# A change to a kernel

A Trainium2 kernel in raw Bass. Each change is traced through the code before it is run; then its result is given, and at the end why.

## The inputs

From the reference program:

~~~python
D_MODEL = 1024
BATCH = 1
SEQ = 1024
DEPTH = 1
D_MIX = 2 * D_MODEL
D_CONV = D_MIX // 2
D_LRU = D_MIX - D_CONV
CONV_GROUPS = 8
LRU_HEADS = 8
LRU_HEAD_DIM = D_LRU // LRU_HEADS
CONV_KERNEL = 31
SHORT_CONV = 4
LRU_C = 8.0
D_IN = 3 * D_CONV + 2 * D_LRU
EPS = 1e-6
GRID_W = 64
CTX_LEN = 256
N_MIXERS = 2
M_HEADS = 4
M_DV = D_MODEL // M_HEADS
M_DK = M_DV // 2
M_CHUNK = 128
M_PROJ = 2 * M_HEADS * M_DK + 2 * M_HEADS * M_DV + 4 * M_HEADS
F_GROUPS = 8
F_GROUP_DIM = D_MODEL // F_GROUPS
FFN_DIM = 2816
CONV_W = 3
_drawn_inputs = setup_inputs
def setup_inputs(seed=0):
    out = dict(first_inputs(seed))
    for name, value in second_inputs(seed + 1).items():
        if name != "x":
            out[name + "_2"] = value
    return out
def setup_inputs(seed=0):
    import zlib
    import numpy as np
    out = dict(_drawn_inputs(seed))
    spreads = {}
    factors = {'dw_b': 3.961,
     'cln_b': 6.651,
     'pw2_b': 3.675,
     'br': 8.0,
     'bi': 5.924,
     'ffn_conv_b_2': 7.823}
    for name, (base, spread) in spreads.items():
        noise = np.random.default_rng([zlib.crc32(name.encode()), seed]).standard_normal(out[name].shape)
        drawn = base * np.exp(spread * noise) if base else spread * noise
        out[name] = __import__('jax').numpy.asarray(drawn.astype(out[name].dtype))
    for name, factor in factors.items():
        out[name] = (out[name] * factor).astype(out[name].dtype)
    return out
~~~

## The kernel

This version passes the check below. Parts that the changes do not touch are left out, as marked.

~~~python
from contextlib import ExitStack
import concourse.bass as bass
from concourse import mybir
F32 = mybir.dt.float32
F32R = mybir.dt.float32r
ALU = mybir.AluOpType
ACT = mybir.ActivationFunctionType
ds = bass.ds
P = 128
EPS = 1e-6
BIG = 1e30
GRID = 64
def block_pair_kernel(nc, A, out):
    x, ctx = A["x"][0], A["ctx_2"][0]
    SEQ, D = x.shape
    CTX = ctx.shape[0]
    KD = D // P
    NT = SEQ // P
# ... lines 19 to 23 left out
    HEADS, DK, DV = 4, P, D // 4
    ALL = CTX + SEQ
    NCH = ALL // P
    HQ = HEADS * DK
    MP = A["m_in_w_2"].shape[2]
# ... lines 29 to 33 left out
    ada_w, m_in_w, m_out_w = A["ada_w_2"][0], A["m_in_w_2"][0], A["m_out_w_2"][0]
# ... lines 35 to 42 left out
    proj_d = dram("proj_d", [MP, ALL])
# ... lines 44 to 69 left out
    place("m_in_b", vec(A["m_in_b_2"][0][0:GATE_ROW]), GATE_ROW // P)
# ... lines 71 to 73 left out
    with ExitStack() as ctxs:
# ... lines 75 to 79 left out
        shared = {}
        def share(total, *events):
            at_count = 0
            for name, n in events:
                shared[name] = (total, at_count)
# ... lines 85 to 93 stand in the diff
            share(f"{a}_then_{b}", (a, n), (b, 0))
        share("pool_stage", ("msum_zero", 1), ("pads_zero", 1))
        def ev(name):
            name = shared.get(name, (name, 0))[0]
            if name not in sems:
                sems[name] = sem(name)
            return sems[name]
# ... lines 101 to 104 left out
        def at(name, n):
            return ev(name), n + (1 if name in BEGIN_AT_ONE else shared.get(name, (name, 0))[1])
        XH = sb("XH", [P, KD, SEQ], F32R)
        XL = sb("XL", [P, KD, SEQ], F32R)
        XCH = sb("XCH", [P, KD, CTX], F32R)
        XCL = sb("XCL", [P, KD, CTX], F32R)
# ... lines 111 to 113 left out
        B1 = sb("B1", [P, KD, SEQ])
        B2 = sb("B2", [P, KD, SEQ])
# ... lines 116 to 121 left out
        ident = sb("ident", [P, P])
# ... lines 123 to 127 left out
        SC = sb("SC", [P, 9, KD])
        eps = sb("eps", [P, 1])
        ones = sb("ones", [P, 1])
        small = sb("small", [P, 6, 16])
# ... lines 132 to 137 left out
        PS = [ctxs.enter_context(nc.psum_tensor(f"PS{b}", [P, SEQ], F32)) for b in range(4)]
        lxpad = SCR[:, VP:VP + LP]
        T = [SCR[:, 0:SEQ], SCR[:, VP:VP + SEQ]] + [SCR[:, VP + LP + SEQ * n:VP + LP + SEQ * (n + 1)] for n in range(5)]
        LS = T[0][:, 0:5 * 2 * HEADS * ALL // P].rearrange("p (q w) -> p q w", q=5)
        b2 = B2[:].rearrange("p k t -> p (k t)")
        b1 = B1[:].rearrange("p k t -> p (k t)")
        ls_t, sg_t, vc_t, th_t, cs_t = (b2[:, n * D:(n + 1) * D] for n in range(3, 8))
        ada_t = b2[:, 0:3 * D].rearrange("p (k n) -> p k n", k=KD)
# ... lines 146 to 151 left out
        late_acc = b1[:, 2 * ALL:2 * ALL + LATE * HALF]
        xsH = XCH[:].rearrange("p k t -> p (k t)")[:, 0:SEQ]
        xsL = XCL[:].rearrange("p k t -> p (k t)")[:, 0:SEQ]
        PIECE = 4 * P
        PIECES = 3 * D // PIECE
        mod_in = [B1[:, 4 * h:4 * h + 4, :].rearrange("p a (b n) -> p (a b) n", n=PIECE) for h in range(2)]
        MOD_PS = PS[2][:, SEQ // 2:SEQ // 2 + 3 * KD]
        LATE_PS = PS[2][:, SEQ // 2:SEQ // 2 + LATE * BLOCKS]
# ... lines 160 to 165 stand in the diff
        def act_tile(n):
            return B1[:, n, :] if n < KD else act_in_t[n % 4]
        def pcol(name, k=0):
            return PV[:, ds(k + col[name], 1)]
        def pvec(name, n):
            return PV[:, col[name]:col[name] + n]
        RF, RI, RB, RM, RZ, RO = (b2[0:36, ALL * n:ALL * (n + 1)] for n in range(6))
        UN = [b1[0:36, ALL * n:ALL * (n + 1)] for n in range(2, 6)] + [RB]
        stage = [b1[:, ALL * n:ALL * (n + 1)] for n in range(2)]
        RQ = [RI, RF, RO, RZ, RM]
        M = []
        for d, flat in enumerate((b1, b2)):
# ... lines 178 to 183 left out
            loaded = [("q", HQ, HEADS), ("k", HQ, HEADS), ("v", D, D // P), ("U", HQ, HEADS), ("M", HQ, HEADS)]
            n_loaded = sum(n for _, n, _ in loaded)
            m["slots"] = []
            for slot, (buf, off) in enumerate(((flat, 0), (SCR, d * n_loaded))):
# ... lines 188 to 204 left out
        hi_done, lo_done, unit_used = sem("hi_done"), sem("lo_done"), sem("unit_used")
        taken = [sem("psum_taken0"), sem("psum_taken1")]
        gates_in = ev("gate_weights_landed")
        class Product:
            unit, tile = 0, 0
            def __init__(self, n, units=None, tiles=None):
                self.U, self.T, self.n = Product.unit, Product.tile, n
                Product.unit += units or n
                Product.tile += tiles or n
                self.end = Product.unit + 2
        L1 = Product(KD, 6 * KD, 6 * KD)
# ... lines 216 to 226 left out
            return 2 * KD + 4 * i + 1
        def cs_unit(i):
            return 2 * KD + 4 * i + 2
        def gate_unit(i):
# ... lines 231 to 236 stand in the diff
        STORES = [(1 + Gx.n - n + 1) // 2 for n in range(2)]
        G5 = Product(KD)
        G6 = Product(2 * KF)
        down = [(k, min(KD, KF - k)) for k in range(0, KF, KD)]
        G7 = [Product(KD) for _ in down]
        LAST_UNIT = Product.unit
        def cols_of(w, k0, kc, c):
            return w[k0 * P:(k0 + kc) * P, :].rearrange("(k p) n -> p k n", p=P)[:, :, ds(c, P)]
# ... lines 245 to 257 left out
            def link(self, ins):
                self.sig(ins)
                self.wait()
        def bc(a, n):
            return a.rearrange("p (h o) -> p h o", o=1).to_broadcast([a.shape[0], a.shape[1], n])
        def recurrence(eng, prepare, heads, step=None, steps=0):
# ... lines 264 to 286 left out
        def _(sp):
            def unit(U, slot, src, kc=KD):
                sp.wait_ge(lo_done, U + 1)
                sp.dma_start(raw[slot][:, 0:kc, :], src).then_inc(landed[slot], 16)
            for name in BEGIN_AT_ONE:
                sp.sem_inc(ev(name), 1)
            sp.wait_ge(*at("stage_zero", 1))
# ... lines 294 to 296 left out
            sp.wait_ge(*at("rms", 1))
            for q in range(PIECES):
# ... lines 299 to 301 left out
                if q == 1:
                    sp.wait_ge(*at("xT_sb", NT))
                    sp.dma_start(xT_d.rearrange("(k p) t -> p k t", p=P), B2[:]).then_inc(ev("xT_out"), 16)
# ... lines 305 to 325 left out
            sp.dma_start(ctxT_d.rearrange("(k p) t -> p k t", p=P),
                         SCR[:, VP:VP + 2 * SEQ].rearrange("p (k t) -> p k t", k=KD)).then_inc(ev("ctxT_out"), 16)
# ... lines 328 to 369 left out
            with sp.Fori(0, KD // 2) as i:
                for s in range(2):
                    unit(G2.U + 2 * i + s, s, cols_of(pw2_w, 0, KD, 2 * P * i + s * P))
                    cs_load(2 * i + s, s, i)
            for s in range(2):
                unit(G3.U + s, s, cols_of(w_out, 0, KD, s * P))
# ... lines 376 to 382 left out
            with sp.Fori(0, KD // 2 - 1) as i:
                for s in range(2):
                    unit(G3.U + 2 + 2 * i + s, s, cols_of(w_out, 0, KD, 2 * P * i + (2 + s) * P))
                    sp.wait_ge(*at(f"res_free{s}", i + 1))
                    sp.dma_start(T[s], xT_d[ds(2 * P * i + (2 + s) * P, P), :]).then_inc(ev(f"res_in{s}"), 16)
            def proj_unit(t, s):
                unit(GxG.U + t, (GxG.U + s) % 2, cols_of(m_in_w, 0, KD, MP - P if isinstance(t, int) and t == 0 else t * P + -P))
            def proj_store(t, s, ctx=False):
                sp.wait_ge(*at("proj_sb", t + 1))
                c0 = 0 if ctx else CTX
# ... lines 393 to 399 stand in the diff
                sp.wait_ge(*at("x2_sb", k + 2))
                sp.dma_start(x2_d.rearrange("(k p) t -> p k t", p=P)[:, k:k + 2, :], B2[:, k:k + 2, :]).then_inc(ev("x2_out"), 16)
            W = ALL // 16
            sp.wait_ge(*at("proj_out0", 16))
            for d in range(2):
# ... lines 405 to 410 stand in the diff
            for t in range(4, 6):
                proj_unit(t, t % 2)
                proj_store(t - 2, t % 2)
            sp.wait_ge(*at("lf_sb", 1))
# ... lines 415 to 418 left out
            for t in range(6, Q_TILES + 3):
                proj_unit(t, t % 2)
                proj_store(t - 2, t % 2)
            def rows_store():
                sp.wait_ge(*at("rows_sb", 1))
                for q, (f, b) in enumerate(zip(RQ, UN)):
                    for d, r in enumerate((f[0:HEADS, :], b[32:32 + HEADS, :])):
# ... lines 426 to 430 left out
                if h >= 2:
                    sp.wait_ge(*at("late_summed", h - 1))
                c = HALF * (EARLY + h)
                sp.dma_start(late_t[h % 2], ada_w.rearrange("(k p) n -> p k n", p=P)[:, :, c:c + HALF]).then_inc(ev(f"late_in{h % 2}"), 16)
# ... lines 435 to 441 stand in the diff
                    late_load(h)
                    h += 1
            assert h == LATE
            for t in range(Gx.n - 1, Gx.n + 1):
                unit(GxG.U + t + 2, (GxG.U + t) % 2, cols_of(m_out_w, 0, KD, (t - Gx.n + 1) * P))
                proj_store(t, t % 2)
# ... lines 448 to 453 left out
            def chunk_load(n, d, slot, outputs=True):
                m = M[d]["slots"][slot]
                if not isinstance(n, int) or n >= 2:
                    sp.wait_ge(*at(f"chunk_free{d}", n + -1))
                c = chunk_of(n, d) * P
                r0 = 0 if outputs else HQ
                sp.dma_start(m["qkv" if outputs else "kv"],
                             proj_d[r0:2 * HQ + D, :].rearrange("(h p) t -> p h t", p=P)[:, :, ds(c, P)]).then_inc(ev(f"chunk_in{d}{slot}"), 16)
                r = NCOL + 2 * HEADS * d
                sp.dma_start(m["UM"], rows_d[r:r + 2 * HEADS, ds(c, P)].rearrange("(o h) t -> o h t", o=1)
                             .to_broadcast([P, 2 * HEADS, P])).then_inc(ev(f"chunk_in{d}{slot}"), 16)
# ... lines 465 to 536 left out
        def _(pool):
# ... lines 538 to 542 left out
            pool.sem_inc(lo_done, 2)
            nc.gpsimd.memset(ident[:], 0.0).then_inc(step.sem, 1)
            nc.gpsimd.memset(avg[:], 1.0 / D).then_inc(step.sem, 1)
            nc.gpsimd.memset(mask[0][:], 0.0).then_inc(step.sem, 1)
            nc.gpsimd.memset(mask[1][:], 0.0).then_inc(step.sem, 1)
            nc.gpsimd.memset(eps[:], EPS).then_inc(step.sem, 1)
# ... lines 549 to 597 left out
            def low_tiles(g, n=None):
                n = n or g.n
                if n >= 2:
                    with pool.Fori(0, n // 2) as i:
                        for s in range(2):
                            low(g.U + 1 + 2 * i + s, (g.U + 1 + s) % 2)
                if n % 2:
                    low(g.U + n, (g.U + n) % 2)
# ... lines 606 to 610 left out
            low_tiles(G1b)
            low_tiles(G2)
            pool.wait_ge(*at("xl_G2", KD))
            nc.gpsimd.memset(T[4], 0.0).then_inc(ev("ssq_ok"), 1)
            nc.gpsimd.memset(T[6], 0.0).then_inc(ev("ssq_ok"), 1)
            def x1_sums(i, n=2):
                for s in range(2):
# ... lines 618 to 620 left out
                    pool.wait_ge(*at("sq_ok", 2 * i + s + 1))
                    pool.wait_ge(*at("ssq_ok", 2 * (2 * i + s) + 2))
                    tt(T[4], T[4], T[3], ALU.add).then_inc(ev("ssq_ok"), 1)
                    tt(T[6], T[6], T[5], ALU.add).then_inc(ev("ssq_ok"), 1)
            x1_sums(0)
# ... lines 626 to 631 stand in the diff
                m = M[d]["slots"][slot]
                pool.wait_ge(*at("w_ok", 2 * j + (2 * NC + d + 1)))
                pool.wait_ge(*at("dc_ps", HEADS * 2 * j + HEADS * (2 * NC + d - 1)))
                tt(M[d]["q2"], m["q"], m["U"], ALU.mult).then_inc(ev("q2_ok"), 1)
            with pool.Fori(0, NT // 2) as i:
# ... lines 637 to 639 left out
            def read_low(c, s):
# ... lines 641 to 644 left out
                pool.sem_inc(ev(f"low_sb{s}"), 1)
            low(G5.U + 1, (G5.U + 1) % 2)
            with pool.Fori(0, NT // 2 - 1) as i:
# ... lines 648 to 687 left out
        def _(act):
            step = Chain(act, "act_step")
            f = nc.scalar.activation
            def high(U, slot, kc=KD):
                act.wait_ge(landed[slot], U // 2 * 16 + 16)
                act.wait_ge(unit_used, U + 1)
                f(wh[slot][:, 0:kc, :], raw[slot][:, 0:kc, :], ACT.Copy).then_inc(hi_done, 1)
            def high_at(base, i, kc=KD):
                act.wait_ge(landed[base % 2], 16 * i + 16 * (base // 2 + 1))
                act.wait_ge(unit_used, 2 * i + (base + 1))
                f(wh[base % 2][:, 0:kc, :], raw[base % 2][:, 0:kc, :], ACT.Copy).then_inc(hi_done, 1)
            def second(g, kc=KD):
                high_at(g.U + 1, 0, kc)
            def tiles(g, evac, opened=True, kc=KD, kc_next=KD):
                def pair(i, first, kcs):
                    for s in range(2):
# ... lines 704 to 707 left out
                        if evac:
                            act.wait_ge(unit_used, 2 * i + (g.U + s + 3))
# ... lines 710 to 717 left out
            act.dma_start(ctx_t, ctx.rearrange("(c p) d -> p c d", p=P)).then_inc(ev("ctx_tok"), 16)
# ... lines 719 to 725 left out
            f(small[:, 1, 0:NT + NC], small[:, 0, 0:NT + NC], ACT.Sqrt, scale=1.0 / D, bias=eps[:]).then_inc(ev("rms"), 1)
            act.wait_ge(*at("pv", 1))
# ... lines 728 to 730 left out
            f(lam4[:, 1, :], lam4[:, 0, :], ACT.Exp, scale=-1.0).then_inc(ev("lam_e"), 1)
            high(0, 0)
            second(L1)
            act.wait_ge(*at("mod_ok", 1))
            for k in range(KD):
                act.wait_ge(*at("h_t", k + 1))
                f(XH[:, k, :], T[5 + k % 2], ACT.Identity, bias=MOD[:, k:k + 1]).then_inc(ev("xh_L1"), 1)
            act.wait_ge(*at("pj", 1))
            act.wait_ge(*at("ctxT_out", 16))
            act.wait_ge(*at("xT_out", 16))
            def hi(U):
# ... lines 742 to 746 left out
                act.wait_ge(unit_used, U + 1)
                f(wh[U % 2][:, 0:kc, :], raw[U % 2][:, 0:kc, :], ACT.Copy).then_inc(hi_done, 1)
            def done(U):
                act.wait_ge(unit_used, U + 3)
            def pj(i, n):
                return PJ[:, i, TAPS + SHORT + n:TAPS + SHORT + n + 1]
            def lx_evac(i):
# ... lines 754 to 756 left out
                f(lxpad[:, SHORT - 1:SHORT - 1 + SEQ], PS[1][:], ACT.Copy).then_inc(ev("lx_sb"), 1)
                act.wait_ge(*at("lx_sb", i + 1))
                act.sem_inc(taken[1], 1)
            for j in range(KD):
# ... lines 761 to 764 left out
                f(sg_t, PS[0][:], ACT.Sigmoid).then_inc(taken[0], 1)
# ... lines 766 to 769 left out
                act.sem_inc(taken[1], 1)
            hi(lx_unit(0) + 2)
            lx_evac(0)
            for i in range(KD):
# ... lines 774 to 779 left out
                act.sem_inc(taken[0], 1)
# ... lines 781 to 788 left out
                act.sem_inc(taken[1], 1)
# ... lines 790 to 793 left out
                f(r_t, PS[2][:], ACT.Sigmoid, bias=pj(i, 2)).then_inc(ev("r_ok"), 1)
                f(i_t, PS[0][:], ACT.Sigmoid, bias=pj(i, 3)).then_inc(ev("i_ok"), 1)
                act.wait_ge(*at("i_ok", i + 1))
                act.sem_inc(taken[0], 1)
# ... lines 798 to 800 left out
                f(th_t, r_t, ACT.Tanh, scale=pj(i, 5)).then_inc(ev("th_raw"), 1)
                f(a_t, r_t, ACT.Exp, scale=pj(i, 4)).then_inc(ev("a_ok"), 1)
# ... lines 803 to 805 left out
                f(r_t, r_t, ACT.Copy, bias=1.0).then_inc(ev("th_ok"), 1)
                act.wait_ge(*at("m2", i + 1))
                f(th_t, th_t, ACT.Sqrt).then_inc(ev("mult_ok"), 1)
# ... lines 809 to 811 left out
            for k in range(KD):
                act.wait_ge(*at(f"lru_in{k % 2}", 16 * (k // 2 + 1)))
                if k == 0:
                    act.wait_ge(unit_used, L1.end)
# ... lines 816 to 821 left out
            for g, k0 in ((G1a, 0), (G1b, KD // 2)):
                tiles(g, lambda t, ps, tk: f(B2[:, ds(t + k0, 1), :].rearrange("p a t -> p (a t)"), ps[:], ACT.Copy).then_inc(tk, 1), g is G1a)
            second(G2)
            act.wait_ge(*at("var_ps", 1))
            f(small[:, 1, 0:NT], PS[3][:, 0:NT], ACT.Sqrt, bias=eps[:]).then_inc(ev("ln_sd"), 1)
            for k in range(KD):
# ... lines 828 to 832 left out
                step.link(f(T[2 + k % 2], B1[:, k, :], ACT.Silu, scale=pcol("cln_g", k), bias=pcol("cln_b", k)))
                if k == 0:
                    act.wait_ge(unit_used, G1b.end)
                f(XH[:, k, :], T[2 + k % 2], ACT.Copy).then_inc(ev("xh_G2"), 1)
            tiles(G2, None)
            def x_used(before, release, k, kc=KD):
                if k < kc - 1:
                    act.wait_ge(*at(release, k + 1))
                else:
                    act.wait_ge(unit_used, before.end)
# ... lines 843 to 846 left out
                x_used(G2, "x_used_G2", k)
                f(XH[:, k, :], B1[:, k, :], ACT.Copy).then_inc(ev("xh_G3"), 1)
            def x1_squares(i, s0=0, s1=2):
                for s in range(s0, s1):
# ... lines 851 to 856 stand in the diff
                    f(T[3], x1, ACT.Square)
                    f(T[5], x1, ACT.Square, scale=pcol("final_g", t)).then_inc(ev("sq_ok"), 1)
            x1_squares(0, 0, 1)
            act.wait_ge(*at("ctx_in", 16))
            act.wait_ge(*at("sc_ok", 1))
# ... lines 862 to 874 stand in the diff
            def proj(t, s, bias, ctx=False, fn=ACT.Identity, scale=None):
                b = (PAIR + s) % 2
                act.wait_ge(unit_used, t + (GxG.U + 3))
                act.wait_ge(*at(f"proj_out{s}", 8 * t + -8 * s))
                if ctx:
                    step.sig(f(stage[s][:, 0:CTX], PS[2 + s][:, 0:CTX], fn, bias=bias))
                step.sig(f(stage[s][:, CTX:ALL], PS[b][:], fn, bias=bias))
                step.wait()
                if scale is not None:
                    step.link(f(stage[s][:, CTX:ALL], stage[s][:, CTX:ALL], ACT.Copy, scale=scale))
                act.sem_inc(ev("proj_sb"), 1)
                act.sem_inc(taken[b], 1)
            def proj_pairs(first, n, ctx=False, fn=ACT.Identity):
                with act.Fori(0, n // 2) as i:
                    step.loop(i, 2 if fn == ACT.Identity and not ctx else 4)
# ... lines 890 to 896 stand in the diff
            for t in range(1, Q_TILES + 1):
                if t >= 2:
                    high_at(GxG.U + t + 1, 0)
                proj(t, t % 2, pcol("m_in_b", t - 1))
                if t == 3:
# ... lines 902 to 908 stand in the diff
            def weights(k, slot, d, seq):
                m = M[d]["slots"][slot]
                n, x, j, y = indices(k, slot, d)
                act.wait_ge(*at(f"chunk_in{d}{slot}", 32 * k + 32))
# ... lines 913 to 917 left out
                act.wait_ge(*at("rec_zero", 1))
                f(M[d]["va"][:, :, 0:DV], PS[1][:].rearrange("p (h e) -> p h e", h=HEADS), ACT.Copy).then_inc(ev("va_ok"), 1)
            def heads(k, slot, d, seq):
# ... lines 921 to 929 left out
                act.sem_inc(ev(f"h_sb{d}"), 1)
            recurrence(act, weights, heads)
            def read_ssq(c, s):
# ... lines 933 to 940 left out
                f(small[:, 4, HEADS * s:HEADS * (s + 1)], small[:, 3, HEADS * s:HEADS * (s + 1)], ACT.Sqrt, scale=1.0 / DV, bias=eps[:]).then_inc(ev("hrms"), 1)
            def gate_load(c, s):
                act.dma_start(T[s].rearrange("p (k t) -> p k t", k=KD),
                              proj_d[GATE_ROW - D:GATE_ROW, :].rearrange("(k p) t -> p k t", p=P)[:, :, ds(P * c + CTX, P)]).then_inc(ev(f"o_in{s}"), 16)
# ... lines 945 to 967 left out
            def y_tiles(i, opened=False):
                if opened:
                    high_at(G5.U + 2, i)
                for s in range(2):
# ... lines 972 to 975 left out
                    act.wait_ge(unit_used, 2 * i + (G5.U + s + 3))
# ... lines 977 to 981 left out
                    act.sem_inc(taken[b], 1)
# ... lines 983 to 986 left out
            act.wait_ge(*at("stat2_ps", 1))
            f(small[:, 1, 0:NT], PS[2][:, 0:NT], ACT.Sqrt, bias=eps[:]).then_inc(ev("n2_sd"), 1)
            for k in range(KD):
# ... lines 990 to 992 left out
                f(T[2 + k % 2], B2[:, k, :], ACT.Square).then_inc(ev("xsq_ok"), 1)
            act.wait_ge(*at("xsq_used", KD))
            act.wait_ge(*at("n2_done", 1))
            f(T[6], PS[3][:], ACT.Sqrt, bias=eps[:]).then_inc(ev("n3_sd"), 1)
            for k in range(KD):
                act.wait_ge(*at("h2_t", k + 1))
                if k == 0:
                    act.wait_ge(unit_used, G5.end)
                f(XH[:, k, :], T[2 + k % 2], ACT.Identity, bias=ADA[:, 3 * KD + k, 0:1]).then_inc(ev("xh_G6"), 1)
            def ffn_tile(j, opened=False):
                high_at(G6.U + 2 if opened else G6.U + 1, j)
                b = G6.T % 2
                act.wait_ge(unit_used, 2 * j + (G6.U + 3))
# ... lines 1006 to 1008 left out
                f(T[1], PS[b][:], ACT.Identity, scale=pcol("ffn_conv_w", j + KF), bias=pcol("ffn_conv_b_2", j)).then_inc(ev("g_sb"), 1)
                act.wait_ge(*at("g_sb", 2 * j + 2))
                act.sem_inc(taken[b], 1)
# ... lines 1012 to 1045 left out
            act.wait_ge(*at("stat4_ps", 1))
            f(small[:, 1, 0:NT], PS[2][:, 0:NT], ACT.Sqrt, bias=eps[:]).then_inc(ev("n4_sd"), 1)
# ... lines 1048 to 1053 left out
        def _(pe):
# ... lines 1055 to 1069 left out
            def tile(U, slot, ps, tk, nth, kc=KD, X=(XH, XL), n=SEQ, **kw):
                pe.wait_ge(lo_done, U + 3)
                pe.wait_ge(tk, nth + 1)
                product(ps, slot, kc, X, n, **kw).then_inc(unit_used, 1)
            def opening(g, ready, kc=KD, before=0):
                pe.wait_ge(lo_done, g.U + 4)
                for s in range(2):
                    pe.wait_ge(taken[(g.T + s) % 2], (g.T + s) // 2 + 1)
                for k in range(kc):
                    pe.wait_ge(*at(ready, before + k + 1))
                    for s in range(2):
                        w, ps = (g.U + s) % 2, PS[(g.T + s) % 2]
                        for n, (W, Y) in enumerate(((wh[w], XH), (wl[w], XH), (wh[w], XL))):
                            for c in range(0, SEQ, 512):
                                last = mm(ps[:, c:c + 512], W[:, k, :], Y[:, k, c:c + 512], start=(k == 0 and n == 0), stop=(k == kc - 1 and n == 2))
                        if k == kc - 1:
                            last.then_inc(unit_used, 1)
            def tiles(g, opened=True, **kw):
                with pe.Fori(1 if opened else 0, g.n // 2) as i:
                    for s in range(2):
                        b = (g.T + s) % 2
                        tile(2 * i + (g.U + s), (g.U + s) % 2, PS[b], taken[b], i + (g.T + s) // 2, **kw)
            def group(g, ready=None, before=0, release=None, kc=KD, opened=False):
                def nth_tile(t, i, **kw):
                    b = (g.T + t) % 2
                    tile(2 * i + (g.U + t), (g.U + t) % 2, PS[b], taken[b], i + (g.T + t) // 2, kc, **kw)
# ... lines 1096 to 1098 left out
                with pe.Fori(1, g.n // 2 - 1) as i:
                    for s in range(2):
                        nth_tile(s, i)
                nth_tile(g.n - 2, 0)
                nth_tile(g.n - 1, 0, release=release)
            def stat(ps, *srcs, event):
                for c in range(0, SEQ, 512):
# ... lines 1106 to 1116 stand in the diff
            pe.sem_inc(taken[0], 1)
            pe.sem_inc(taken[1], 1)
            pe.wait_ge(*at("consts", 3))
            for c in range(NT):
                if c % 2 == 0:
# ... lines 1122 to 1124 left out
                for k in range(KD):
                    last = nc.tensor.transpose(PS[c % 2][:, k * P:(k + 1) * P], B1[:, c, k * P:(k + 1) * P], ident[:])
                last.then_inc(ev("xT_ps"), 1)
            pe.wait_ge(*at("stage_in", 16 * len(stage_rows)))
            for t in range(NST):
                last = nc.tensor.transpose(PS[2][:, t * P:(t + 1) * P], SCR[:, t * P:(t + 1) * P], ident[:])
            last.then_inc(ev("stage_ps"), 1)
            pe.wait_ge(*at("diag", 1))
            for c in range(2):
                last = mm(PS[3][:, 512 * c:512 * c + 512], avg[:], T[3][:, 512 * c:512 * c + 512], start=True, stop=True)
            last.then_inc(ev("r_ps"), 1)
            pe.wait_ge(*at("ctxn", 1))
# ... lines 1137 to 1140 left out
            last.then_inc(ev("ctxT_ps"), 1)
            pe.wait_ge(*at("pv", 1))
# ... lines 1143 to 1155 left out
            def gates(i):
# ... lines 1157 to 1159 left out
                pe.wait_ge(taken[0], KD + 2 * i + 2)
# ... lines 1161 to 1167 left out
                last.then_inc(unit_used, 1)
            opening(L1, "xl_L1")
            for U in range(2, 2 * KD):
                tile(U, U % 2, PS[U % 2], taken[U % 2], U // 2)
            tile(lx_unit(0), 0, PS[1], taken[1], KD)
            for i in range(KD):
                tile(ls_unit(i), 1, PS[0], taken[0], KD + 2 * i)
                if 1 <= i <= EARLY:
                    ada(i - 1)
                tile(cs_unit(i), 0, PS[1], taken[1], KD + 2 * i + 1)
                gates(i)
                if i + 1 < KD:
                    tile(lx_unit(i + 1), 0, PS[1], taken[1], KD + 2 * i + 2)
# ... lines 1181 to 1184 left out
            pe.wait_ge(*at("ada_sb", EARLY))
            stat(PS[2], msum_t, event="mean_ps")
            tiles(G1b, False)
            pe.wait_ge(*at("var_ok", 1))
            token_stat(PS[3], T[5], sums="var_ps", diag="ln_diag", event="ln_r")
# ... lines 1190 to 1205 stand in the diff
                tile(GxG.U + t, (GxG.U + t) % 2, PS[(GxG.T + t) % 2], taken[(GxG.T + t) % 2], (GxG.T + t) // 2)
            def proj_pairs(first, n, ctx):
                with pe.Fori(0, n // 2) as i:
                    for u in range(2):
                        t = first + u
                        b, w = (GxG.T + t) % 2, (GxG.U + t) % 2
                        if ctx:
                            pe.wait_ge(lo_done, 2 * i + (GxG.U + t + 3))
# ... lines 1214 to 1220 stand in the diff
                last = mm(LATE_PS[:, c:c + 1], late_acc[:, c * P:(c + 1) * P], ones[:], start=True, stop=True)
            last.then_inc(ev("late_ps"), 1)
            proj_pairs(Q_TILES + KV_TILES + KD - 1, 2, False)
            DC = [PS[2][:, 512:512 + VW], PS[0][:, 512:512 + VW]]
            DEN = PS[0][:, SEQ - HEADS:SEQ]
            pe.wait_ge(taken[0], (G5.T + 1) // 2 + 1)
            pe.wait_ge(taken[1], G5.T // 2 + 1)
            pe.wait_ge(*at("gate_rows_in", 16))
            for c in range(NCH):
                last = nc.tensor.transpose(PS[1][:, NCOL * c:NCOL * (c + 1)], ROWS[:, P * c:P * (c + 1)], ident[0:NCOL, 0:NCOL])
            last.then_inc(ev("cols_ps"), 1)
            def transposes(k, slot, d, seq):
# ... lines 1233 to 1235 left out
                if isinstance(x, int) and x == 0:
                    pe.wait_ge(*at("cols_sb", 1))
                pe.wait_ge(*at("kw_ok", x))
                for h in range(HEADS):
                    nc.tensor.transpose(PS[0][:, h * P:(h + 1) * P], m["k"][:, h, :], ident[:])
# ... lines 1241 to 1290 left out
            for c in range(2):
                pe.wait_ge(*at("xl_r", (c + 1) * NT // 2))
                for s in range(2):
                    if c == 0:
                        pe.wait_ge(*at(f"yT_free{(G5.T + s) % 2}", NT // 2))
                    w, ps = (G5.U + s) % 2, PS[(G5.T + s) % 2]
# ... lines 1297 to 1300 left out
                    if c == 1:
                        last.then_inc(unit_used, 1)
# ... lines 1303 to 1326 left out
        def _(dve):
# ... lines 1328 to 1340 left out
            V.memset(SCR[:, 0:NST * P], 0.0).then_inc(ev("stage_zero"), 1)
            for c in range(NT):
                dve.wait_ge(*at("xT_ps", c + 1))
                V.tensor_copy(B2[:, :, c * P:(c + 1) * P], PS[c % 2][:].rearrange("p (k t) -> p k t", k=KD)).then_inc(ev("xT_sb"), 1)
            dve.wait_ge(*at("stage_ps", 1))
            V.tensor_copy(PV[:], PS[2][:, 0:NST * P]).then_inc(ev("pv"), 1)
            dve.wait_ge(*at("rms", 1))
            dve.wait_ge(*at("consts", 3))
            def diagonals(dst, n, event):
                step.link(V.reciprocal(small[:, 2, 0:n], small[:, 1, 0:n]))
                step.link(V.tensor_scalar(small[:, 3, 0:NT], small[:, 2, 0:NT], float(D), None, ALU.mult))
                V.tensor_tensor(dst.rearrange("p (c t) -> p c t", t=P), ident[:].rearrange("p (o t) -> p o t", o=1).to_broadcast([P, NT, P]),
                                bc(small[:, 3, 0:NT], P), ALU.mult).then_inc(ev(event), 1)
# ... lines 1354 to 1357 left out
            dve.sem_inc(ev("ctxn"), 1)
# ... lines 1359 to 1369 left out
            dve.wait_ge(*at("ctxT_ps", 1))
# ... lines 1371 to 1374 left out
            dve.sem_inc(ev("ctxT_sb"), 1)
            dve.wait_ge(*at("pv", 1))
            dve.wait_ge(*at("lam_e", 1))
# ... lines 1378 to 1390 left out
            dve.sem_inc(ev("pj"), 1)
# ... lines 1392 to 1399 left out
            dve.sem_inc(ev("mod_ok"), 1)
            dve.wait_ge(*at("r_ps", 1))
# ... lines 1402 to 1405 left out
            for k in range(KD):
                if k >= 2:
                    dve.wait_ge(*at("xl_L1", k - 1))
                V.scalar_tensor_tensor(out=T[5 + k % 2], in0=B2[:, k, :], scalar=SC[:, 0, k:k + 1], in1=PS[3][:], op0=ALU.mult, op1=ALU.mult).then_inc(ev("h_t"), 1)
# ... lines 1410 to 1449 left out
            def products(acc, w, v, event):
# ... lines 1451 to 1455 left out
                ins.then_inc(ev(event), 1)
# ... lines 1457 to 1482 left out
            stt = V.scalar_tensor_tensor
# ... lines 1484 to 1486 left out
            dve.sem_inc(ev("sc_ok"), 1)
            conv_steps(CONV_AT[KD], KD * STEPS)
            dve.wait_ge(*at("mean_ps", 1))
# ... lines 1490 to 1497 left out
            dve.sem_inc(ev("var_ok"), 1)
            dve.wait_ge(*at("ln_sd", 1))
            diagonals(T[6], NT, "ln_diag")
            dve.wait_ge(*at("ln_r", 1))
# ... lines 1502 to 1509 left out
            def tiles(g, evac, n=None, first=0, end=None):
                end = end or g.n // 2
                def pair(i):
                    for s in range(2):
                        b = (g.T + s) % 2
                        dve.wait_ge(unit_used, 2 * i + (g.U + s + 3))
# ... lines 1516 to 1527 left out
            def g2(t, s, i, ps, tk):
# ... lines 1529 to 1532 left out
                dve.sem_inc(tk, 1)
                dve.sem_inc(ev(f"cs_free{s}"), 1)
            dve.wait_ge(*at("xl_G2", KD))
            tiles(G2, g2, None, 0, KD // 2 - 1)
            def g2_last(s):
                b = (G2.T + s) % 2
                dve.wait_ge(unit_used, G2.U + KD + s + 1)
# ... lines 1540 to 1548 left out
            def g3(t, s, i, ps, tk):
                row = B2[:, ds(t, 1), :].rearrange("p a t -> p (a t)")
                step.link(V.tensor_tensor(T[2], ps[:], row, ALU.add))
                dve.sem_inc(tk, 1)
                dve.wait_ge(*at(f"res_in{s}", 16 * i + 16))
                stt(out=row, in0=T[2], scalar=SC[:, 1, :][:, ds(t, 1)], in1=T[s], op0=ALU.mult, op1=ALU.add).then_inc(ev("x1_ok"), 1)
                dve.wait_ge(*at("x1_ok", t + 1))
                dve.sem_inc(ev(f"res_free{s}"), 1)
            tiles(G3, g3, 1, 0, 1)
            dve.wait_ge(*at("ctx_in", 16))
            for k in range(KD):
                tmp = T[2][:, 0:CTX]
                step.link(V.tensor_scalar(tmp, cn[:, k, :], SC[:, 4, k:k + 1], ADA[:, k, 1:2], ALU.mult, ALU.add))
                dve.wait_ge(*at("xh_c", k + 1))
                V.tensor_tensor(XCL[:, k, :], tmp, XCH[:, k, :].bitcast(F32), ALU.subtract).then_inc(ev("xl_c"), 1)
# ... lines 1564 to 1588 stand in the diff
            dve.wait_ge(*at("f_e", 1))
            log1p(LS[:, 1, :], LS[:, 2, :], LS[:, 3, :], LS[:, 4, :])
            stt(out=LS[:, 0, :], in0=LS[:, 0, :], scalar=0.0, in1=LS[:, 4, :], op0=ALU.min, op1=ALU.subtract).then_inc(ev("lf_sb"), 1)
            def reverse(dst, src):
                for a, b in ((0, CTX), (CTX, ALL)):
                    step.link(V.tensor_copy(dst[32:32 + HEADS, a:b], src[32:32 + HEADS, a:b][:, ::-1]))
# ... lines 1595 to 1614 left out
            dve.sem_inc(ev("rows_sb"), 1)
# ... lines 1616 to 1634 left out
            dve.sem_inc(ev("rec_zero"), 1)
# ... lines 1636 to 1642 left out
            def weigh(k, slot, d, seq):
                m, w = M[d]["slots"][slot], M[d]
                n, x, j, y = indices(k, slot, d)
                if seq:
                    dve.wait_ge(*at(f"chunk_in{d}{slot}", 32 * k + 32))
                    step.link(V.tensor_tensor(m["M"], m["M"], bc(col(COLS, 0, n, d), P), ALU.subtract))
                    stt(out=m["M"], in0=m["M"], scalar=0.0, in1=mask[d][:].rearrange("p (o t) -> p o t", o=1).to_broadcast([P, HEADS, P]), op0=ALU.max, op1=ALU.add).then_inc(ev("d_ok"), 1)
                dve.wait_ge(*at("t_ps", x + 1))
                V.tensor_tensor(w["kw"], PS[0][:, 0:HQ].rearrange("p (h n) -> p h n", h=HEADS), bc(col(ECOL, 1, n, d), P), ALU.mult).then_inc(ev("kw_ok"), 1)
                if seq:
                    dve.wait_ge(*at("s_ps", y + 1))
                    dve.wait_ge(*at("e_ok", y + 1))
                    V.tensor_tensor(w["p"], PS[2][:, 0:HQ].rearrange("p (h n) -> p h n", h=HEADS), m["M"], ALU.mult).then_inc(ev("p_ok"), 1)
            def heads(k, slot, d, seq):
                n, x, j, y = indices(k, slot, d)
                if seq:
# ... lines 1659 to 1663 left out
                    V.reciprocal(r, r).then_inc(ev("rec_ok"), 1)
# ... lines 1665 to 1672 left out
                dve.sem_inc(ev(f"chunk_free{d}"), 1)
            recurrence(dve, weigh, heads, step, 4 * 3)
            def read_sum(c, s, i):
                dve.wait_ge(*at(f"h_in{s}", 32 * i + 32))
                row = B1[:, ds(c, 1), :]
                V.tensor_tensor(row, row, B2[:, ds(c, 1), :], ALU.add).then_inc(ev("hs_ok"), 1)
            def read_norm(c, s, i):
# ... lines 1680 to 1684 left out
                V.tensor_tensor(HN[s].rearrange("p (h e) -> p h e", h=HEADS), B1[:, ds(c, 1), :].rearrange("p a (h e) -> p (a h) e", h=HEADS),
                                bc(small[:, 5, HEADS * s:HEADS * (s + 1)], DV), ALU.mult).then_inc(ev("hn_ok"), 1)
            def read_gate(c, s, i):
# ... lines 1688 to 1692 left out
                dve.sem_inc(ev(f"yT_free{s}"), 1)
# ... lines 1694 to 1713 left out
            dve.wait_ge(*at("n2_sd", 1))
            diagonals(T[6], NT, "n2_diag")
            dve.wait_ge(*at("n2_r", 1))
            for k in range(KD):
# ... lines 1718 to 1720 left out
                stt(out=B2[:, k, :], in0=B1[:, k, :], scalar=SC[:, 6, k:k + 1], in1=T[k % 2], op0=ALU.mult, op1=ALU.add).then_inc(ev("x3_sb"), 1)
            dve.sem_inc(ev("n2_done"), 1)
            dve.wait_ge(*at("n3_sd", 1))
# ... lines 1724 to 1728 left out
            for k in range(KD):
                if k >= 2:
                    dve.wait_ge(*at("xl_G6", k - 1))
                stt(out=T[2 + k % 2], in0=B2[:, k, :], scalar=SC[:, 7, k:k + 1], in1=T[6], op0=ALU.mult, op1=ALU.mult).then_inc(ev("h2_t"), 1)
# ... lines 1733 to 1745 left out
            def ffn_act(j, dst):
                b = (G6.T + 1) % 2
                dve.wait_ge(unit_used, 2 * j + (G6.U + 4))
                dve.wait_ge(*at("ffn_silu", j + 1))
                V.tensor_tensor(dst, PS[b][:], T[3], ALU.mult).then_inc(ev("act_sb"), 1)
                dve.wait_ge(*at("act_sb", j + 1))
                dve.sem_inc(taken[b], 1)
# ... lines 1753 to 1773 left out
            for g, (k0, kc) in enumerate(down):
                if g:
                    down_low(g, 0, kc)
                def down_evac(t, s, i, ps, tk, g=g):
# ... lines 1778 to 1781 left out
                    dve.sem_inc(tk, 1)
                tiles(G7[g], down_evac)
            dve.wait_ge(*at("n4_sd", 1))
            diagonals(T[6], NT, "n4_diag")
            dve.wait_ge(*at("n4_r", 1))
            for c in range(2):
                half = slice(c * SEQ // 2, (c + 1) * SEQ // 2)
                for k in range(KD):
                    step.link(V.tensor_tensor(B1[:, k, half], B1[:, k, half], PS[2][:, half], ALU.mult))
                    stt(out=B1[:, k, half], in0=B1[:, k, half], scalar=SC[:, 8, k:k + 1], in1=B2[:, k, half], op0=ALU.mult, op1=ALU.add).then_inc(ev("fin_ok"), 1)
# ... lines 1792 to 1811 left out
~~~

## The check

Each version is built for the chip and then run in the instruction-level simulator with its race detector on. The run must end, and the outputs must be finite and agree with the reference within bounds. A version can fail by a data race, a semaphore race, a deadlock, NaN or inf, wrong values, a read of memory that it has not written, or a refusal by the build. The simulator fills memory that was never written with NaN and refuses most reads of bytes that still belong to an earlier tile.

## Change 1, to the kernel above

~~~diff
--- before.py
+++ after.py
@@ -85,9 +85,9 @@
                 at_count += n
         share("x_high", ("xh_L1", KD), ("xh_G1", KD), ("xh_G2", KD), ("xh_G3", KD), ("xh_c", KD), ("xh_Gx", KD), ("xh_r", NT), ("xh_G6", KD), ("xh_G7", KF))
         share("x_low", ("xl_L1", KD), ("xl_G1", KD), ("xl_G2", KD), ("xl_G3", KD), ("xl_c", KD), ("xl_Gx", KD), ("xl_r", NT), ("xl_G6", KD), ("xl_G7", KF))
-        share("dve_stage", *((n, 1) for n in ("stage_zero", "pv", "diag", "ctxn", "pj", "mod_ok", "sc_ok", "var_ok", "ln_diag", "n1_ms", "lf_sb", "rows_sb", "rec_zero", "n2_diag", "n2_done", "n4_diag")))
-        share("pe_stage", *((n, 1) for n in ("stage_ps", "r_ps", "ctxT_ps", "mean_ps", "var_ps", "ln_r", "stat1_ps", "stat1_ps2", "stat2_ps", "n2_r", "stat4_ps", "n4_r")))
-        share("act_stage", *((n, 1) for n in ("rms", "lam_e", "ln_sd", "n1_sd2", "n1_sd1", "f_e", "n2_sd", "n3_sd", "n4_sd")))
+        share("dve_stage", *((n, 1) for n in ("stage_zero", "pv", "diag", "ctxn", "pj", "mod_ok", "sc_ok", "var_ok", "ln_diag", "n1_ms", "n1_diag", "n1_diag1", "n1_copy", "lf_sb", "rows_sb", "rec_zero", "n2_diag", "n2_done", "n4_diag")))
+        share("pe_stage", *((n, 1) for n in ("stage_ps", "r_ps", "ctxT_ps", "mean_ps", "var_ps", "ln_r", "stat1_ps", "stat1_ps2", "n1_r2", "n1_r1", "stat2_ps", "n2_r", "stat4_ps", "n4_r")))
+        share("act_stage", *((n, 1) for n in ("rms", "lam_e", "ln_sd", "n1_sd1", "n1_sd2", "f_e", "n2_sd", "n3_sd", "n4_sd")))
         for a, b, n in (("xsh", "w_ok", KD), ("xsl", "va_ok", KD), ("i_ok", "kw_ok", KD), ("r_ok", "t_ps", KD), ("th_ok", "e_ok", KD),
                         ("m2", "q2_ok", KD), ("mult_ok", "d_ok", KD), ("lx_sb", "s_ps", KD), ("ls_sb", "den_ps", KD), ("a_ok", "num_ps", KD),
                         ("xT_sb", "hs_ok", NT)):
@@ -160,6 +160,7 @@
         cn = B1[:, 4:6, :].rearrange("p a (b t) -> p (a b) t", t=CTX)
         xs_t, r_t, i_t, a_t, msum_t = T[2:7]
         lru_t = (T[2], T[1])
+        kctx = b1[:, 2 * ALL:2 * ALL + HQ // P * CTX].rearrange("p (h t) -> p h t", t=CTX)
         ctx_t = SCR[:, VP + LP + 3 * SEQ:].rearrange("p (c d) -> p c d", c=NC)
         HN = T[4:6]
         act_in_t = (T[4], T[5], T[6], T[1])
@@ -231,6 +232,7 @@
             return 2 * KD + 4 * i + 3
         G1a, G1b = Product(KD // 2), Product(KD // 2)
         G2, G3 = Product(KD), Product(KD)
+        CX = Product(HQ // P)
         GxG, Gx = Product(1), Product(GATE_ROW // P)
         Q_TILES, KV_TILES = HQ // P, (HQ + D) // P
         PAIR = GxG.T % 2
@@ -393,7 +395,13 @@
                 dst, src = (proj_d[GATE_ROW:MP, c0:ALL], stage[s][P - 4 * HEADS:P, c0:ALL]) if isinstance(t, int) and t == 0 else \
                     (proj_d[ds(t * P + -P, P), c0:ALL], stage[s][:, c0:ALL])
                 sp.dma_start(dst, src).then_inc(ev(f"proj_out{s}"), 16)
-            for t in range(4):
+            for t in range(CX.n):
+                unit(CX.U + t, (CX.U + t) % 2, cols_of(m_in_w, 0, KD, HQ + P * t))
+            for t in range(2):
+                proj_unit(t, t % 2)
+            sp.wait_ge(*at("kctx_sb", CX.n))
+            sp.dma_start(proj_d[HQ:2 * HQ, 0:CTX].rearrange("(h p) t -> p h t", p=P), kctx).then_inc(ev("kctx_out"), 16)
+            for t in range(2, 4):
                 proj_unit(t, t % 2)
             proj_store(0, 0, True)
             for k in range(0, KD, 2):
@@ -405,6 +413,7 @@
                 r = GATE_ROW + (2 * d + 1) * HEADS
                 sp.dma_start(LS[64 * d:64 * d + 64, 0, :], proj_d[r:r + HEADS, :].rearrange("h (a w) -> (h a) w", w=W)).then_inc(ev("f_in"), 16)
             sp.wait_ge(*at("x2_out", 16 * KD // 2))
+            sp.wait_ge(*at("kctx_out", 16))
             sp.dma_start(RI[0:HEADS, :], proj_d[GATE_ROW:GATE_ROW + HEADS, :]).then_inc(ev("rows_in"), 16)
             sp.dma_start(UN[0][32:32 + HEADS, :], proj_d[GATE_ROW + 2 * HEADS:GATE_ROW + 3 * HEADS, :]).then_inc(ev("rows_in"), 16)
             proj_store(1, 1)
@@ -435,7 +444,7 @@
             h = 0
             for t in range(Q_TILES + 1, Gx.n - 1):
                 proj_unit(t + 2, t % 2)
-                proj_store(t, t % 2, t <= Q_TILES + KV_TILES)
+                proj_store(t, t % 2, 2 * Q_TILES < t <= Q_TILES + KV_TILES)
                 if t == Q_TILES + 4:
                     rows_store()
                 if t >= Q_TILES + 6 and h < LATE:
@@ -626,6 +635,7 @@
             with pool.Fori(1, KD // 2 - 1) as i:
                 x1_sums(i)
             x1_sums(KD // 2 - 1, n=1)
+            low_tiles(CX)
             low_tiles(GxG)
             low_tiles(Gx)
             def q2(j, d, slot):
@@ -851,6 +861,8 @@
                     if not (isinstance(i, int) and i == 0 and s == 0):
                         high_at(G3.U + 1 + s, i)
                     t = 2 * i + s
+                    if isinstance(i, int) and t == KD - 1:
+                        high_at(CX.U + 1, 0)
                     act.wait_ge(*at("x1_ok", t + 1))
                     act.wait_ge(*at("ssq_ok", 2 * t + 2))
                     x1 = B2[:, ds(t, 1), :].rearrange("p a t -> p (a t)")
@@ -862,13 +874,21 @@
             for k in range(KD):
                 f(XCH[:, k, :], cn[:, k, :], ACT.Identity, scale=SC[:, 4, k:k + 1], bias=ADA[:, k, 1:2]).then_inc(ev("xh_c"), 1)
             x1_squares(0, 1, 2)
-            with act.Fori(1, KD // 2) as i:
+            with act.Fori(1, KD // 2 - 1) as i:
                 x1_squares(i)
-            high_at(Gx.U, 0)
-            act.wait_ge(*at("n1_ms", 1))
-            f(T[1], T[1], ACT.Sqrt).then_inc(ev("n1_sd2"), 1)
-            act.wait_ge(*at("stat1_ps", 1))
-            f(T[3], PS[2][:], ACT.Sqrt, bias=eps[:]).then_inc(ev("n1_sd1"), 1)
+            x1_squares(KD // 2 - 1)
+            for t in range(CX.n):
+                b = (CX.T + t) % 2
+                act.wait_ge(unit_used, CX.U + t + 3)
+                f(kctx[:, t, :], PS[b][:, 0:CTX], ACT.Identity, bias=pcol("m_in_b", Q_TILES + t)).then_inc(ev("kctx_sb"), 1)
+                act.wait_ge(*at("kctx_sb", t + 1))
+                act.sem_inc(taken[b], 1)
+                high_at(CX.U + t + 2, 0)
+                if t == 1:
+                    act.wait_ge(*at("stat1_ps", 1))
+                    f(small[:, 1, 0:NT], PS[2][:, 0:NT], ACT.Sqrt, bias=eps[:]).then_inc(ev("n1_sd1"), 1)
+                    act.wait_ge(*at("n1_ms", 1))
+                    f(small[:, 1, NT:2 * NT], small[:, 2, NT:2 * NT], ACT.Sqrt).then_inc(ev("n1_sd2"), 1)
             for k in range(KD):
                 act.wait_ge(*at("x2n", k + 1))
                 f(XH[:, k, :], T[4 + k % 2], ACT.Identity, bias=ADA[:, k, 0:1]).then_inc(ev("xh_Gx"), 1)
@@ -890,7 +910,7 @@
                     for u in range(2):
                         high_at(GxG.U + first + u + 1, i)
                         proj(2 * i + (first + u), (first + u) % 2, pcol("m_in_b", 2 * i + (first + u - 1)), ctx, fn,
-                             None if ctx else pcol("m_norm_g_2", 2 * i + u))
+                             pcol("m_norm_g_2", 2 * i + u) if fn == ACT.Sigmoid else None)
                 step.done(n // 2)
             high_at(GxG.U + 2, 0)
             proj(0, 0, pcol("gate_b"), True)
@@ -902,7 +922,8 @@
                     act.wait_ge(*at("f_in", 32))
                     step.link(f(LS[:, 1, :], LS[:, 0, :], ACT.Abs))
                     f(LS[:, 1, :], LS[:, 1, :], ACT.Exp, scale=-1.0).then_inc(ev("f_e"), 1)
-            proj_pairs(Q_TILES + 1, KV_TILES, True)
+            proj_pairs(Q_TILES + 1, Q_TILES)
+            proj_pairs(2 * Q_TILES + 1, KV_TILES - Q_TILES, True)
             proj_pairs(Q_TILES + KV_TILES + 1, KD, False, ACT.Sigmoid)
             act.wait_ge(*at("cols_sb", 1))
             f(ECOL, COLS[:, :, 2 * HEADS:NCOL], ACT.Exp).then_inc(ev("ecol"), 1)
@@ -1106,11 +1127,13 @@
                     for n, src in enumerate(srcs):
                         last = mm(ps[:, c:c + 512], avg[:], src[:, c:c + 512], start=(n == 0), stop=(n == len(srcs) - 1))
                 last.then_inc(ev(event), 1)
-            def token_stat(ps, *srcs, sums, diag, event):
+            def token_sums(ps, *srcs, event):
                 for c in range(NT):
                     for n, src in enumerate(srcs):
                         last = mm(ps[:, c:c + 1], src[:, P * c:P * (c + 1)], avg[:, 0:1], start=(n == 0), stop=(n == len(srcs) - 1))
-                last.then_inc(ev(sums), 1)
+                last.then_inc(ev(event), 1)
+            def token_stat(ps, *srcs, sums, diag, event):
+                token_sums(ps, *srcs, event=sums)
                 pe.wait_ge(*at(diag, 1))
                 stat(ps, T[6], event=event)
             pe.sem_inc(unit_used, 2)
@@ -1190,16 +1213,23 @@
             opening(G2, "xl_G2")
             group(G2, release="x_used_G2", opened=True)
             group(G3, "xl_G3")
-            pe.wait_ge(*at("ssq_ok", 2 * KD))
-            pe.wait_ge(*at("sq_ok", KD))
-            stat(PS[2], T[4], T[3], event="stat1_ps")
-            stat(PS[3], T[6], T[5], event="stat1_ps2")
+            pe.wait_ge(*at("xl_c", KD))
+            for t in range(CX.n):
+                if t == 2:
+                    pe.wait_ge(*at("ssq_ok", 2 * KD))
+                    pe.wait_ge(*at("sq_ok", KD))
+                    for q, srcs in enumerate(((T[4], T[3]), (T[6], T[5]))):
+                        token_sums(PS[2][:, NT * q:NT * (q + 1)], *srcs, event=("stat1_ps", "stat1_ps2")[q])
+                b = (CX.T + t) % 2
+                tile(CX.U + t, (CX.U + t) % 2, PS[b], taken[b], (CX.T + t) // 2, X=(XCH, XCL), n=CTX)
+            pe.wait_ge(*at("n1_diag", 1))
+            stat(PS[3], T[6], event="n1_r2")
+            pe.wait_ge(*at("n1_diag1", 1))
+            stat(PS[2], T[3], event="n1_r1")
             def ctx_product(s, w):
                 return product(PS[2 + s][:, 0:CTX], w, KD, (XCH, XCL), CTX)
             pe.wait_ge(lo_done, GxG.U + 3)
-            pe.wait_ge(*at("xl_c", KD))
-            pe.wait_ge(*at("n1_sd1", 1))
-            pe.wait_ge(*at("n1_ms", 1))
+            pe.wait_ge(*at("n1_copy", 1))
             ctx_product(0, GxG.U % 2)
             opening(GxG, "xl_Gx")
             for t in range(2, Q_TILES + 1):
@@ -1214,7 +1244,8 @@
                             pe.wait_ge(taken[b], i + ((GxG.T + t) // 2 + 1))
                             ctx_product(t % 2, w)
                         tile(2 * i + (GxG.U + t), w, PS[b], taken[b], i + (GxG.T + t) // 2)
-            proj_pairs(Q_TILES + 1, KV_TILES, True)
+            proj_pairs(Q_TILES + 1, Q_TILES, False)
+            proj_pairs(2 * Q_TILES + 1, KV_TILES - Q_TILES, True)
             proj_pairs(Q_TILES + KV_TILES + 1, KD - 2, False)
             pe.wait_ge(*at("late_summed", LATE))
             for c in range(LATE * BLOCKS):
@@ -1564,25 +1595,33 @@
                 dve.wait_ge(*at("xl_c", k + 1))
             tiles(G3, g3, 1, 1)
             dve.wait_ge(*at("stat1_ps", 1))
-            step.link(V.tensor_scalar(T[1], PS[2][:], EPS, EPS, ALU.add, ALU.mult))
+            ms2 = small[:, 2, NT:2 * NT]
+            step.link(V.tensor_scalar(ms2, PS[2][:, 0:NT], EPS, EPS, ALU.add, ALU.mult))
             dve.wait_ge(*at("stat1_ps2", 1))
-            step.link(V.tensor_tensor(T[1], T[1], PS[3][:], ALU.add))
-            dve.sem_inc(ev("n1_ms"), 1)
+            V.tensor_tensor(ms2, ms2, PS[2][:, NT:2 * NT], ALU.add).then_inc(ev("n1_ms"), 1)
+            dve.wait_ge(*at("n1_sd1", 1))
             dve.wait_ge(*at("n1_sd2", 1))
-            step.link(V.reciprocal(T[1], T[1]))
+            step.link(V.reciprocal(small[:, 4, 0:2 * NT], small[:, 1, 0:2 * NT]))
+            step.link(V.tensor_scalar(small[:, 3, 0:2 * NT], small[:, 4, 0:2 * NT], float(D), None, ALU.mult))
+            for dst, q, event in ((T[6], 1, "n1_diag"), (T[3], 0, "n1_diag1")):
+                V.tensor_tensor(dst.rearrange("p (c t) -> p c t", t=P), ident[:].rearrange("p (o t) -> p o t", o=1).to_broadcast([P, NT, P]),
+                                bc(small[:, 3, NT * q:NT * (q + 1)], P), ALU.mult).then_inc(ev(event), 1)
+            dve.wait_ge(*at("n1_r2", 1))
             def x_low(k):
                 dve.wait_ge(*at("xh_Gx", k + 1))
                 stt(out=XL[:, k, :], in0=T[4 + k % 2], scalar=ADA[:, k, 0:1], in1=XH[:, k, :].bitcast(F32), op0=ALU.add, op1=ALU.subtract).then_inc(ev("xl_Gx"), 1)
             for k in range(KD):
                 if k >= 2:
                     dve.wait_ge(*at("xl_Gx", k - 1))
-                stt(out=T[4 + k % 2], in0=B2[:, k, :], scalar=SC[:, 5, k:k + 1], in1=T[1], op0=ALU.mult, op1=ALU.mult).then_inc(ev("x2n"), 1)
+                stt(out=T[4 + k % 2], in0=B2[:, k, :], scalar=SC[:, 5, k:k + 1], in1=PS[3][:], op0=ALU.mult, op1=ALU.mult).then_inc(ev("x2n"), 1)
                 dve.wait_ge(*at("x2n", k + 1))
+                if k == 0:
+                    dve.wait_ge(*at("n1_r1", 1))
+                    V.tensor_copy(T[0], PS[2][:]).then_inc(ev("n1_copy"), 1)
                 if k >= 1:
                     x_low(k - 1)
             x_low(KD - 1)
-            dve.wait_ge(*at("n1_sd1", 1))
-            step.link(V.reciprocal(T[0], T[3]))
+            dve.wait_ge(*at("n1_copy", 1))
             for k in range(KD):
                 stt(out=B2[:, k, :], in0=B2[:, k, :], scalar=pcol("final_g", k), in1=T[0], op0=ALU.mult, op1=ALU.mult).then_inc(ev("x2_sb"), 1)
             dve.wait_ge(*at("f_in", 32))
~~~

### Trace

1. Hunks in order.
 - Stage counters gain n1_diag, n1_diag1, n1_copy (dve) and n1_r2, n1_r1 (pe). n1_sd1 and n1_sd2 swap (act).
 - `kctx` is a new view of b1.
 - `CX = Product(4)` is inserted before GxG.
 - SP loads four K weight tiles, stores kctx, waits `kctx_out` before the row loads, and drops the context part of the K stores.
 - Pool adds `low_tiles(CX)`.
 - ACT peels the last x1_squares trip, evacuates CX, and takes its square roots on [P,8].
 - ACT `proj_pairs` splits K from V, with the scale only for Sigmoid.
 - PE splits `token_sums` out of `token_stat`, runs CX around the sums, adds two broadcasts, and splits K from V.
 - DVE computes the norms per token, makes two diagonals, and copies PS[2] to T[0].

2. Does CX disturb slots or parity? It adds 4 units and 4 tiles, both even, so `GxG.U % 2`, `GxG.T % 2` and PAIR hold. PE uses `taken[b], (CX.T + t) // 2`; ACT raises `taken[b]` once per CX tile, so Gx counts follow on. `unit_used` starts at 2, so `CX.U + t + 3` means unit CX.U+t is complete. Closed.

3. Can weight staging stall?
 - ACT's last trip converts G3.U+8 = CX.U, then `high_at(CX.U + 1, 0)`, which needs unit_used >= CX.U+2, the last G3 tile. That tile needs lows ahead of it and DVE evacuation, neither of which needs ACT's later square.
 - The CX loop converts CX.U+2 at t=0, CX.U+3 at t=1, CX.U+4 = GxG.U at t=2, and CX.U+5 = GxG.U+1 at t=3, matching the removed `high_at(Gx.U, 0)`.
 - `low_tiles(CX)` covers CX.U+1 to CX.U+4.
 - SP loads the CX units and proj_unit(0) and (1) before `kctx_sb`. GxG.U+1 needs lo_done GxG.U+2, the low of CX.U+3, which comes from ACT at t=1.
 - At t=1 ACT waits stat1_ps, which PE sends after CX tile 1 and before tile 2.
 No cycle appears among the printed lines.

4. Are kctx bytes free? ALL = 1280, so kctx spans b1 2560..3583, in B1 rows 2 and 3. `stage` ends at 2560 and `cn` starts at 4096. The XH and XL readers of B1 for G3 finish before G3's first tile completes, hence before a CX unit completes. UN[0] overlaps at 2560..3839, but `sp.wait_ge(*at("kctx_out", 16))` precedes its load. late_acc also overlaps; its loads are issued much later on SP. Closed by that wait.

5. Is the K context complete in DRAM? kctx goes to `proj_d[HQ:2 * HQ, 0:CTX]`. Tiles 5..8 are K, and `2 * Q_TILES < t` makes the context store start at t=9. PE and ACT both run tiles 5..8 without context and 9..16 with it. Bias `Q_TILES + t` equals index 4 for K tile 5, which is `t - 1`. The step count is 2 per pair for Identity without context, matching one `sig` per proj; Sigmoid keeps 4. Columns 0..1279 are all written.

6. Is the arithmetic the same? Sums give M1 and M2 per token. DVE forms eps·(M1+eps)+M2. ACT takes sqrt(M1+eps) and the square root of the former. Reciprocals times D, put on diagonals and multiplied by avg = 1/D, broadcast the factors. x2n uses the M2 factor in PS[3], and x2 uses the M1 factor via T[0]. Column ranges 0..15 fit `small` [P,6,16]. Values agree.

7. Are the broadcast buffers ordered? DVE overwrites T[6] and T[3] after stat1_ps2, so PE has read them. PE waits n1_diag then n1_diag1, matching DVE's issue order. PS[2] is rewritten by `stat` after n1_diag1, which follows both statistic reads (`n1_sd1` is awaited by DVE). `ctx_product(0, ...)` waits n1_copy. PS[3] is read by x2n, and the next writer follows `xl_Gx`. All closed.

8. Does accumulation survive packing two sums into one bank? Each column's start matmul clears the bank's bits, but its accumulating matmul follows at once and later columns only clear bits, not data. Per the Trainium skill's PSUM page this leaves finished columns intact. Values are safe.

9. What orders readers of those columns against the second sum? PE writes `PS[2][:, NT * q:NT * (q + 1)]`: q=0 is columns 0..7, q=1 is columns 8..15, both inside the first 2 KiB bank of PS[2] (512 fp32). stat1_ps fires after column 7's last matmul; PE goes straight on to columns 8..15, 16 more matmuls with no wait.

10. After `dve.wait_ge(*at("stat1_ps", 1))` DVE runs `tensor_scalar(ms2, PS[2][:, 0:NT], ...)`; it waits stat1_ps2 only afterwards. After the same count ACT runs `f(small[:, 1, 0:NT], PS[2][:, 0:NT], ACT.Sqrt, ...)`. So PE's writes of columns 8..15 and these two reads are unordered, in one bank and on all four quadrants. The old code put the second sum in PS[3], another bank. The Trainium skill's PSUM page says a TensorE write with a reader in one bank × quadrant collides even at disjoint columns.

11. Is there a second unordered pair there? ACT's Sqrt and DVE's tensor_scalar read the same columns after the same event with nothing between them. The same page includes ScalarE-read with VectorE-read as a collision. ACT may come late through high(CX.U+3) work at t=1; DVE is already waiting.

12. Weighing: staging, aliasing, counters and arithmetic close. The remaining fault is the PS[2] bank shared by the running second sum and the readers of the first, unordered by any line. No bytes overlap there, so values would be right if only bytes were compared; a detector that follows banks meets it at the first read after stat1_ps. The forecast is a PSUM bank conflict, with real doubt over whether disjoint columns are reported.

Verdict before the run: it fails with a data race (chance of passing: 42 in 100).

### Result

The version failed with a data race.

~~~text
PsumBankConflict: PSUM bank conflict (core 0): DVE READ(PS2) and the earlier PE WRITE(PS2) both use PSUM bank 4, partitions 0-31, and nothing orders them: the earlier instruction is PE instruction #3402 and engine DVE is only synchronized with PE instructions through #3392.
Prior Instruction I-7073 :  PE Matmult out=[dt.float32@PS2_set+12:[[1024, 128], [1, 1]]] in=[dt.float32@avg_set:[[128, 128], [1, 1]], dt.float32@SCR_set+5668:[[7204, 128], [1, 128]]] start_tensor_calc=False stop_tensor_calc=True tile_size=(128, 128) tile_position=(0, 0) 
Current Instruction I-11568 : DVE TensorScalarPtr wait:S[pe_stage]>=7 out=[dt.float32@small_set+40:[[96, 128], [1, 8]]] in=[dt.float32@PS2_set:[[1024, 128], [1, 8]], 0.000001, 0.000001] op0=AluOpType.add reverse0=False op1=AluOpType.mult reverse1=False apply_transpose=False is_tensor_scalar_addr=False is_scalar_tensor_tensor=False is_tensor_tensor_scan=False negate_second_output=False  update:S[dve_step]++1
~~~

## Trying a fix

Steps 9 and 10 found this: DVE I-11568, released by `pe_stage` >= 7 (`stat1_ps`), reads bank 4 while PE #3402, I-7073, writes column 12 of PS2; DVE knows PE only through #3392. Both readers need PE past `stat1_ps2`, and ACT's read also needs `n1_ms`, for step 11's pair.

~~~diff
--- before.py
+++ after.py
@@ -886,7 +886,6 @@
                 high_at(CX.U + t + 2, 0)
                 if t == 1:
-                    act.wait_ge(*at("stat1_ps", 1))
+                    act.wait_ge(*at("n1_ms", 1))
                     f(small[:, 1, 0:NT], PS[2][:, 0:NT], ACT.Sqrt, bias=eps[:]).then_inc(ev("n1_sd1"), 1)
-                    act.wait_ge(*at("n1_ms", 1))
                     f(small[:, 1, NT:2 * NT], small[:, 2, NT:2 * NT], ACT.Sqrt).then_inc(ev("n1_sd2"), 1)
             for k in range(KD):
@@ -1595,8 +1594,7 @@
                 dve.wait_ge(*at("xl_c", k + 1))
             tiles(G3, g3, 1, 1)
-            dve.wait_ge(*at("stat1_ps", 1))
+            dve.wait_ge(*at("stat1_ps2", 1))
             ms2 = small[:, 2, NT:2 * NT]
             step.link(V.tensor_scalar(ms2, PS[2][:, 0:NT], EPS, EPS, ALU.add, ALU.mult))
-            dve.wait_ge(*at("stat1_ps2", 1))
             V.tensor_tensor(ms2, ms2, PS[2][:, NT:2 * NT], ALU.add).then_inc(ev("n1_ms"), 1)
             dve.wait_ge(*at("n1_sd1", 1))
~~~

DVE now reads the bank only after PE's last sum, and ACT only after DVE's second read, which raises `n1_ms`. PE reaches `stat1_ps2` without either reader, and ACT already waited for `n1_ms` at t=1, so no cycle is added. No count changes, and `n1_sd1` still precedes `n1_sd2`. The next writer, `n1_r1`, follows both reads. The remaining risk is a fault elsewhere in the large change, in `kctx` or the split projection loops, that this stop hid. Chance of passing: 85 in 100.

The patched version passed the check.

The run confirms that with both hunks the reported conflict is gone and no other fault shows; the patched version was not run on a chip. The patch cures the fault by ordering both readers after the second sum. It gives up any overlap of the first statistic's reads with that sum, and ACT's first Sqrt with DVE's work up to `n1_ms`. Putting the second sum back in PS[3] would free DVE's first read, but ACT's read and DVE's read of PS[2] would still have to be ordered with each other. Neither hunk was tested alone.

## Why change 1 failed

The rule comes from the message and from the Trainium skill's PSUM page: two engines may not access one bank and quadrant at once, even at disjoint columns. Before the change, the second statistic went to PS[3], and ACT's read of PS[2] came after `n1_ms`, so after DVE's.

That page measured TensorE writes against VectorE reads raising a collision with wrong read data, so a chip is exposed wherever the accesses meet in time; this kernel on a chip is not run.

The trace in hindsight. Steps 9 and 10 decided it.

One point rested on a guess. Step 4 says of late_acc "its loads are issued much later on SP": the printed `late_load` fills `late_t`, while late_acc's writers are left out.

Step 12's "real doubt over whether disjoint columns are reported" is settled: they are. Step 11's second pair, ACT's Sqrt against DVE's read, is not named by the message; the patched version lacks it, since ACT now waits for `n1_ms` before its read. Step 3 limits itself to printed lines, and parts of the pool's low conversions are left out; the passing run shows no stall there.

To carry over. When a change packs a second matmul result beside one that another engine already reads, compare PSUM banks and quadrants, not columns, and check that each write to the reader's bank and quadrant is ordered either before or after the read, and that readers on two engines are ordered with each other there.
